# Moving the rounded high-half weight copies of project_block from the Vector engine to the Scalar engine

A Trainium2 kernel in raw Bass, reviewed for correctness before it was run.

## The reference

~~~python
import math
import numpy as np
import jax
import jax.numpy as jnp
from jax import lax
D_MODEL = 1024
BATCH = 1
SEQ = 512
DEPTH = 1
CHUNK = 64
EPS = 1e-6
ADA_PARTS = 6
M_HEADS = 4
M_HEAD_DIM = 256
M_WIDTH = M_HEADS * M_HEAD_DIM
CONV_WIDTH = 4
F_BIAS_LO = 3.0
F_BIAS_HI = 6.0
D_HEADS = 4
D_QK_DIM = 128
D_V_DIM = 2 * D_QK_DIM
D_QK_WIDTH = D_HEADS * 2 * D_QK_DIM
D_V_WIDTH = D_HEADS * D_V_DIM
Q_BLOCK = 128
IN_WIDTH = 2 * M_WIDTH + M_WIDTH + M_WIDTH + 2 * M_HEADS + 2 * D_QK_WIDTH + D_V_WIDTH + 2 * D_MODEL
P_HEADS = 8
N_KEYS = 128
N_EXPERTS = N_KEYS * N_KEYS
P_TOPK = 16
P_QUERY_DIM = 256
P_HALF = P_QUERY_DIM // 2
P_TOKEN_BLOCK = 128
kernel_name = "hybrid_mlstm_diffattn_peer_block"
def rms_norm(x, gain):
    xf = x.astype(jnp.float32)
    y = xf * lax.rsqrt(jnp.mean(xf * xf, axis=-1, keepdims=True) + EPS)
    return (y * gain.astype(jnp.float32)).astype(x.dtype)
def lambda_init(layer):
    return 0.8 - 0.6 * math.exp(-0.3 * layer)
def causal_depthwise_conv(x, w, b):
    y = lax.conv_general_dilated(
        x, w[:, None, :].astype(x.dtype), window_strides=(1,),
        padding=[(CONV_WIDTH - 1, 0)], dimension_numbers=("NWC", "WIO", "NWC"),
        feature_group_count=x.shape[-1])
    return y + b.astype(x.dtype)
def mlstm_chunkwise(q, k, v, log_i, log_f):
    B, H, S, Dh = q.shape
    nc = S // CHUNK
    def to_chunks(t):
        return jnp.moveaxis(t.reshape(B, H, nc, CHUNK, *t.shape[3:]), 2, 0)
    causal = jnp.tril(jnp.ones((CHUNK, CHUNK), dtype=bool))
    def step(carry, inp):
        C, n, m = carry
        qb, kb, vb, lib, lfb = inp
        b = jnp.cumsum(lfb, axis=-1)
        a = b + m[..., None]
        d = jnp.where(causal, b[..., :, None] - b[..., None, :] + lib[..., None, :], -jnp.inf)
        m_t = jnp.maximum(a, jnp.max(d, axis=-1))
        w_inter = jnp.exp(a - m_t)
        s = jnp.einsum("bhtd,bhsd->bhts", qb, kb) * jnp.exp(d - m_t[..., None])
        num = jnp.einsum("bhts,bhsd->bhtd", s, vb) + w_inter[..., None] * jnp.einsum("bhvk,bhtk->bhtv", C, qb)
        den = jnp.sum(s, axis=-1) + w_inter * jnp.einsum("bhk,bhtk->bht", n, qb)
        h = num / jnp.maximum(jnp.abs(den), jnp.exp(-m_t))[..., None]
        m_new = m_t[..., -1]
        g_prev = jnp.exp(b[..., -1] + m - m_new)
        g_s = jnp.exp(b[..., -1:] - b + lib - m_new[..., None])
        C_new = g_prev[..., None, None] * C + jnp.einsum("bhs,bhsv,bhsk->bhvk", g_s, vb, kb)
        n_new = g_prev[..., None] * n + jnp.einsum("bhs,bhsk->bhk", g_s, kb)
        return (C_new, n_new, m_new), h
    init = (jnp.zeros((B, H, Dh, Dh), jnp.float32),
            jnp.zeros((B, H, Dh), jnp.float32),
            jnp.zeros((B, H), jnp.float32))
    xs = (to_chunks(q), to_chunks(k), to_chunks(v), to_chunks(log_i), to_chunks(log_f))
    _, hs = lax.scan(step, init, xs)
    return jnp.moveaxis(hs, 0, 2).reshape(B, H, S, Dh)
def diff_attention(q, k, v, lam):
    B, S, H, _, dqk = q.shape
    nqb = S // Q_BLOCK
    scale = dqk ** -0.5
    key_chunk = jnp.arange(S) // CHUNK
    q_blocks = jnp.moveaxis(q.reshape(B, nqb, Q_BLOCK, H, 2, dqk), 1, 0)
    def block(args):
        qb, blk = args
        q_chunk = (blk * Q_BLOCK + jnp.arange(Q_BLOCK)) // CHUNK
        mask = key_chunk[None, :] <= q_chunk[:, None]
        s = jnp.einsum("bqhcd,bkhcd->bhcqk", qb, k).astype(jnp.float32) * scale
        p = jax.nn.softmax(jnp.where(mask, s, -jnp.inf), axis=-1)
        a = p[:, :, 0] - lam * p[:, :, 1]
        return jnp.einsum("bhqk,bkhd->bqhd", a.astype(v.dtype), v)
    out = lax.map(block, (q_blocks, jnp.arange(nqb)))
    return jnp.moveaxis(out, 0, 1).reshape(B, S, H, v.shape[-1])
def hybrid_mixer(h, lam_init, w_in, b_if, conv_w, conv_b, m_head_gain, lam_q1, lam_k1, lam_q2, lam_k2,
                 d_head_gain, w_br_m, w_br_d, w_out):
    B, S, _ = h.shape
    proj = h @ w_in
    sizes = (2 * M_WIDTH, M_WIDTH, M_WIDTH, 2 * M_HEADS, D_QK_WIDTH, D_QK_WIDTH, D_V_WIDTH, D_MODEL, D_MODEL)
    m_qk, m_v, m_o, m_if, d_q, d_k, d_v, g_m, g_d = jnp.split(proj, np.cumsum(sizes)[:-1].tolist(), axis=-1)
    m_qk = jax.nn.silu(causal_depthwise_conv(m_qk, conv_w, conv_b))
    mq, mk = jnp.split(m_qk, 2, axis=-1)
    def heads(t):
        return t.reshape(B, S, M_HEADS, M_HEAD_DIM).transpose(0, 2, 1, 3).astype(jnp.float32)
    gate_pre = (m_if + b_if).astype(jnp.float32).transpose(0, 2, 1)
    log_i = gate_pre[:, :M_HEADS]
    log_f = jax.nn.log_sigmoid(gate_pre[:, M_HEADS:])
    cell = mlstm_chunkwise(heads(mq), heads(mk) * (M_HEAD_DIM ** -0.5), heads(m_v), log_i, log_f)
    cell = cell.transpose(0, 2, 1, 3).astype(h.dtype)
    y_m = rms_norm(cell, m_head_gain.reshape(M_HEADS, M_HEAD_DIM)).reshape(B, S, M_WIDTH) * jax.nn.sigmoid(m_o)
    f32 = jnp.float32
    lam = (jnp.exp(jnp.sum(lam_q1.astype(f32) * lam_k1.astype(f32)))
           - jnp.exp(jnp.sum(lam_q2.astype(f32) * lam_k2.astype(f32))) + lam_init)
    att = diff_attention(d_q.reshape(B, S, D_HEADS, 2, D_QK_DIM),
                         d_k.reshape(B, S, D_HEADS, 2, D_QK_DIM),
                         d_v.reshape(B, S, D_HEADS, D_V_DIM), lam)
    y_d = rms_norm(att, d_head_gain.reshape(D_HEADS, D_V_DIM)).reshape(B, S, D_V_WIDTH) * (1.0 - lam_init)
    merged = jax.nn.sigmoid(g_m) * (y_m @ w_br_m) + jax.nn.sigmoid(g_d) * (y_d @ w_br_d)
    return merged @ w_out
def peer_ffn(h, w_query, sub_keys, expert_u, expert_v):
    T, D = h.shape
    qry = (h @ w_query).reshape(T, P_HEADS, 2, P_HALF)
    scores = jnp.einsum("thcd,hcnd->thcn", qry, sub_keys).astype(jnp.float32)
    s_top, i_top = lax.top_k(scores, P_TOPK)
    cand_s = (s_top[:, :, 0, :, None] + s_top[:, :, 1, None, :]).reshape(T, P_HEADS, P_TOPK * P_TOPK)
    cand_i = (i_top[:, :, 0, :, None] * N_KEYS + i_top[:, :, 1, None, :]).reshape(T, P_HEADS, P_TOPK * P_TOPK)
    best_s, best_pos = lax.top_k(cand_s, P_TOPK)
    expert_idx = jnp.take_along_axis(cand_i, best_pos, axis=-1)
    gates = jax.nn.softmax(best_s, axis=-1).astype(h.dtype)
    nb = T // P_TOKEN_BLOCK
    def block(args):
        hb, eb, gb = args
        act = jax.nn.gelu(jnp.einsum("td,thkd->thk", hb, expert_u[eb]), approximate=False)
        return jnp.einsum("thk,thkd->td", act * gb, expert_v[eb])
    out = lax.map(block, (h.reshape(nb, P_TOKEN_BLOCK, D),
                          expert_idx.reshape(nb, P_TOKEN_BLOCK, P_HEADS, P_TOPK),
                          gates.reshape(nb, P_TOKEN_BLOCK, P_HEADS, P_TOPK)))
    return out.reshape(T, D)
def setup_inputs(seed: int = 0) -> dict:
    key = jax.random.key(seed)
    ks = jax.random.split(key, 26)
    f32 = jnp.float32
    def nrm(k, shape, scale):
        return jax.random.normal(k, shape, f32) * scale
    def gain(k, width):
        return 1.0 + nrm(k, (DEPTH, width), 0.05)
    f_bias = jnp.linspace(F_BIAS_LO, F_BIAS_HI, M_HEADS, dtype=f32)
    b_if = jnp.concatenate([nrm(ks[9], (DEPTH, M_HEADS), 0.1),
                            f_bias + nrm(ks[10], (DEPTH, M_HEADS), 0.1)], axis=-1)
    return {
        "x": nrm(ks[0], (BATCH, SEQ, D_MODEL), 1.0),
        "c": nrm(ks[1], (BATCH, D_MODEL), 1.0),
        "w_ada": nrm(ks[2], (DEPTH, D_MODEL, ADA_PARTS * D_MODEL), 0.5 * D_MODEL ** -0.5),
        "b_ada": nrm(ks[3], (DEPTH, ADA_PARTS * D_MODEL), 0.01),
        "g_pre_mix": gain(ks[4], D_MODEL),
        "g_post_mix": gain(ks[5], D_MODEL),
        "g_pre_ffn": gain(ks[6], D_MODEL),
        "g_post_ffn": gain(ks[7], D_MODEL),
        "w_in": nrm(ks[8], (DEPTH, D_MODEL, IN_WIDTH), D_MODEL ** -0.5),
        "b_if": b_if,
        "conv_w": nrm(ks[11], (DEPTH, CONV_WIDTH, 2 * M_WIDTH), CONV_WIDTH ** -0.5),
        "conv_b": nrm(ks[12], (DEPTH, 2 * M_WIDTH), 0.01),
        "m_head_gain": gain(ks[13], M_WIDTH),
        "lam_q1": nrm(ks[14], (DEPTH, D_QK_DIM), 0.1),
        "lam_k1": nrm(ks[15], (DEPTH, D_QK_DIM), 0.1),
        "lam_q2": nrm(ks[16], (DEPTH, D_QK_DIM), 0.1),
        "lam_k2": nrm(ks[17], (DEPTH, D_QK_DIM), 0.1),
        "d_head_gain": gain(ks[18], D_V_WIDTH),
        "w_br_m": nrm(ks[19], (DEPTH, M_WIDTH, D_MODEL), M_WIDTH ** -0.5),
        "w_br_d": nrm(ks[20], (DEPTH, D_V_WIDTH, D_MODEL), D_V_WIDTH ** -0.5),
        "w_out": nrm(ks[21], (DEPTH, D_MODEL, D_MODEL), D_MODEL ** -0.5),
        "w_query": nrm(ks[22], (DEPTH, D_MODEL, P_HEADS * P_QUERY_DIM), D_MODEL ** -0.5),
        "sub_keys": nrm(ks[23], (DEPTH, P_HEADS, 2, N_KEYS, P_HALF), P_HALF ** -0.5),
        "expert_u": nrm(ks[24], (DEPTH, N_EXPERTS, D_MODEL), D_MODEL ** -0.5),
        "expert_v": nrm(ks[25], (DEPTH, N_EXPERTS, D_MODEL), (P_HEADS * P_TOPK) ** -0.5),
    }
def reference(x, c, w_ada, b_ada, g_pre_mix, g_post_mix, g_pre_ffn, g_post_ffn, w_in, b_if, conv_w, conv_b,
              m_head_gain, lam_q1, lam_k1, lam_q2, lam_k2, d_head_gain, w_br_m, w_br_d, w_out,
              w_query, sub_keys, expert_u, expert_v):
    B, S, D = x.shape
    for l in range(DEPTH):
        ada = (jax.nn.silu(c) @ w_ada[l] + b_ada[l])[:, None, :]
        shift1, scale1, gate1, shift2, scale2, gate2 = jnp.split(ada, ADA_PARTS, axis=-1)
        h = rms_norm(x, g_pre_mix[l]) * (1.0 + scale1) + shift1
        y = hybrid_mixer(h, lambda_init(l), w_in[l], b_if[l], conv_w[l], conv_b[l], m_head_gain[l],
                         lam_q1[l], lam_k1[l], lam_q2[l], lam_k2[l], d_head_gain[l],
                         w_br_m[l], w_br_d[l], w_out[l])
        x = x + gate1 * rms_norm(y, g_post_mix[l])
        h = rms_norm(x, g_pre_ffn[l]) * (1.0 + scale2) + shift2
        y = peer_ffn(h.reshape(B * S, D), w_query[l], sub_keys[l], expert_u[l], expert_v[l]).reshape(B, S, D)
        x = x + gate2 * rms_norm(y, g_post_ffn[l])
    return x
_drawn_inputs = setup_inputs
def setup_inputs(seed=0):
    import zlib
    import numpy as np
    out = dict(_drawn_inputs(seed))
    spreads = {}
    factors = {'g_post_ffn': 4.135, 'conv_b': 7.845}
    for name, (base, spread) in spreads.items():
        noise = np.random.default_rng([zlib.crc32(name.encode()), seed]).standard_normal(out[name].shape)
        drawn = base * np.exp(spread * noise) if base else spread * noise
        out[name] = jnp.asarray(drawn.astype(out[name].dtype))
    for name, factor in factors.items():
        out[name] = (out[name] * factor).astype(out[name].dtype)
    return out
~~~

## The kernel before

This version passed the check below.

Parts that the change does not touch are left out, as marked.

~~~python
import math
from contextlib import ExitStack
import numpy as np
import concourse.bass as bass
from concourse import mybir
F32 = mybir.dt.float32
F32R = mybir.dt.float32r
U32 = mybir.dt.uint32
ALU = mybir.AluOpType
ACT = mybir.ActivationFunctionType
AX_X = mybir.AxisListType.X
P = 128
D = 1024
T = 512
KD = D // P
NT = T // P
EPS = 1e-6
HEADS = 4
DH = 256
DQK = 128
CHUNK = 64
CONV = 4
PH = 8
NK = 128
TOPK = 16
HALVES = 2
GC = 256
LAM_INIT = 0.8 - 0.6 * math.exp(-0.3 * 0)
NEG = -3.0e38
C_QK, C_MV, C_MO, C_IF = 0, 2 * D, 3 * D, 4 * D
C_DQ = C_IF + 2 * HEADS
C_DV, C_GM, C_GD = C_DQ + 2 * D, C_DQ + 3 * D, C_DQ + 4 * D
R_BADA, R_GPREMIX, R_GPOSTMIX, R_GPREFFN, R_GPOSTFFN, R_CONVB, R_C, NROWS_A = 0, 48, 56, 64, 72, 80, 96, 104
R_CONVW, R_MGAIN, R_DGAIN, NROWS_B = 0, 64, 72, 80
def wait(eng, sem, value):
    if isinstance(value, int) and value <= 0:
        return
    eng.wait_ge(sem, value)
def pairs(eng, count, peel, peel_last=False):
    first, end = int(peel), count - int(peel_last)
    if peel:
        yield 0
    if end == first + 1:
        yield first
    elif end > first:
        with eng.Fori(first, end) as it:
            yield it
    if peel_last and count > first:
        yield count - 1
def settled(eng, value):
    return value if isinstance(value, int) else eng.snap(value)
HBUF = 4
BEGUN, BEGUN_K = 2, 7
class Alloc:
# ... lines 55 to 62 left out
    def sb(self, name, shape, dt=F32):
        return self.stack.enter_context(self.nc.sbuf_tensor(f"{self.tag}_{name}", shape, dt))
    def ps(self, name, shape, dt=F32):
        return self.stack.enter_context(self.nc.psum_tensor(f"{self.tag}_{name}", shape, dt))
    def sem(self, name):
        Alloc.sems.append(self.nc.alloc_semaphore(f"{self.tag}_{name}"))
# ... lines 69 to 71 left out
def recycle_semaphores(nc, keep):
    nc.clear_and_free_semaphores([sem for sem in Alloc.sems if sem not in keep])
    nc.all_engine_barrier()
    Alloc.sems = []
# ... lines 76 to 79 left out
def ada_columns(eng_sum, w_cols, silu_c, acc, step_done, count0, late=None):
    for k in range(KD):
        if late is not None and k == KD // 2:
            eng_sum.wait_ge(late, 16)
        if k == 0:
# ... lines 85 to 90 left out
def head_block(nc, con, slots, A, x_src, hi, lo):
    PAIRS_OF, LAST = [(p, KD // 2 + p) for p in range(KD // 2)], KD // 2 - 1
    ROWS_OF = [*PAIRS_OF[0], *(pair[0] for pair in PAIRS_OF[1:])]
    w_ada_of = lambda g: A["w_ada"][g].rearrange("p (k n) -> p k n", k=KD)
    with Alloc(nc, "head") as al:
# ... lines 96 to 117 left out
        acc_step, row_done, row_kept, summed_up, ada_done, scale_done, lam_in, lam_prod, lam_sum, lam_exp, lam_done = map(
            al.sem, ("acc_step", "row_done", "row_kept", "summed_up", "ada_done", "scale_done", "lam_in", "lam_prod", "lam_sum",
                     "lam_exp", "lam_done"))
        summed, meaned, powed, normed, act_normed, turned, modded, hi_done, lo_done, w_hi, w_lo = map(
            al.sem, ("summed", "meaned", "powed", "normed", "act_normed", "turned", "modded", "hi_done", "lo_done",
                     "w_hi", "w_lo"))
        block = al.block()
        def rows(eng, dst, r, src, n, sem):
            eng.dma_start(dst[r:r + n, :], src.rearrange("(r p) -> r p", p=P)).then_inc(sem, 16)
        @block.sync
        def _(sp):
# ... lines 129 to 240 left out
        def _(act):
# ... lines 242 to 251 left out
            def keep_row(i):
                act.wait_ge(row_done, i + 1)
                if i >= 2:
                    act.wait_ge(summed_up, 1 if i < 4 else i - 2)
                act.activation(row[i % 2][:], ps_row[0:1, 0:GC], ACT.Copy).then_inc(row_kept, 1)
            keep_row(0)
            for t in range(NT):
# ... lines 259 to 265 left out
            for t in range(NT // 2, NT):
                act.activation(x[:, t], x[:, t], ACT.Copy, scale=rstd[:, t:t + 1]).then_inc(act_normed, 1)
            def split_hi(s):
                act.wait_ge(slots.landed[s], 16)
                act.activation(slots.whi[s][:], slots.raw[s][:], ACT.Copy).then_inc(w_hi, 1)
            keep_row(2)
            for p in range(LAST + 1):
# ... lines 273 to 281 left out
                for k in (2 * p, 2 * p + 1):
# ... lines 283 to 286 left out
                    act.activation(hi[:, k], ps[k % 4][:], ACT.Identity, bias=con.ada[:, k:k + 1],
                                   scale=con.scale_a[:, k:k + 1]).then_inc(hi_done, 1)
        @block.vector
        def _(dve):
            dve.wait_ge(a_turned, 1)
# ... lines 292 to 302 left out
            def split_lo(s):
                dve.wait_ge(w_hi, s + 1)
                dve.tensor_tensor(slots.wlo[s][:], slots.raw[s][:], as_f32(slots.whi[s][:]),
                                  ALU.subtract).then_inc(w_lo, 1)
# ... lines 307 to 358 left out
def project_block(nc, tag, slots, sections, make, ada=None, following=None, before=1, parts=False, begun=(), begun_k=0, closing=None,
                  between=None, third_here=False, third_next=False):
    with Alloc(nc, tag) as al:
        raw, landed, base = slots.raw, slots.landed, 16 * slots.loads
# ... lines 363 to 366 left out
        part_hi, part_lo = al.sem("part_hi"), al.sem("part_lo")
        w_hi, w_lo, units = al.sem("w_hi"), al.sem("w_lo"), al.sem("units")
        freed = [al.sem(f"freed{i}") for i in range(4)]
        al.freed, al.banks = freed, bank
# ... lines 371 to 386 left out
        def _(sp):
            if between:
                between[2](sp)
            for kind, groups, load, operand, gb, ub, per in plan:
                for it in range(groups // 2):
                    for s in range(2):
                        if gb + it > 0 and not (third_here and gb + 2 * it + s == 2):
                            src = load(sp, it, s)
                            wait(sp, w_lo, gb + 2 * it + s - 1 - before)
                            sp.dma_start(raw[s][:], src).then_inc(landed[s], 16)
                        n = gb + 2 * it + s - 1 - (from_group if ada else 0)
                        if ada and 0 <= n < to_group - from_group:
                            wait(sp, acc_step, KD * n)
                            col = ada0 * P + n * GC
                            sp.dma_start(ada_w[:], w_ada[col // GC].rearrange("p (k n) -> p k n", k=KD)).then_inc(ada_in, 16)
            if following:
                sp.wait_ge(w_lo, g0 - 1 - before)
                sp.dma_start(raw[0][:], following(sp, 0, 0)).then_inc(landed[0], 16)
            if ada and g0 == to_group:
                n = to_group - from_group - 1
                sp.wait_ge(acc_step, KD * n)
                col = ada0 * P + n * GC
                sp.dma_start(ada_w[:], w_ada[col // GC].rearrange("p (k n) -> p k n", k=KD)).then_inc(ada_in, 16)
            if following:
                sp.wait_ge(w_lo, g0 - before)
                sp.dma_start(raw[1][:], following(sp, 0, 1)).then_inc(landed[1], 16)
            if third_next:
                sp.wait_ge(w_lo, g0 + 1 - before)
                sp.dma_start(raw[0][:], following(sp, 1, 0)).then_inc(landed[0], 16)
        @block.gpsimd
        def _(pool):
            if between:
                between[3](pool)
            for kind, groups, load, operand, gb, ub, per in plan:
                for it in pairs(pool, groups // 2, gb == 0):
                    for s in range(2):
                        if isinstance(it, int) and gb + 2 * it + s < ahead:
                            continue
                        pool.wait_ge(w_hi, gb + 2 * it + s + 1 - before)
                        pool.tensor_tensor(wlo[s][:], raw[s][:], as_f32(whi[s][:]), ALU.subtract).then_inc(w_lo, 1)
            if following:
                pool.wait_ge(w_hi, g0 + 1 - before)
                pool.tensor_tensor(wlo[0][:], raw[0][:], as_f32(whi[0][:]), ALU.subtract).then_inc(w_lo, 1)
        @block.tensor
        def _(pe):
# ... lines 432 to 437 left out
            for sec, (kind, groups, load, operand, gb, ub, per) in enumerate(plan):
                if between and between[0] == sec:
                    between[1](pe)
                for it in pairs(pe, groups // 2, gb == 0):
                    for s in range(2):
                        group = gb + 2 * it + s if isinstance(it, int) else KD
                        if group >= ahead:
                            pe.wait_ge(w_lo, gb + 2 * it + s + 1 - before)
                        xh, xl = operand(s)
                        for c in range(per):
                            b = (s * per + c) % 4
                            use = (ub + s * per + c) // 4 + it * (2 * per // 4)
                            wait(pe, freed[b], use)
                            ks = range(KD)
                            if group == 0 and c < len(begun):
                                ks = range(begun_k, KD)
                            for k in ks:
                                if parts and group == before and c == 0 and k % 2 == 0:
                                    if k < KD - 2:
                                        pe.wait_ge(part_lo, k // 2 + 1)
                                    else:
                                        pe.wait_ge(w_lo, 1)
                                if kind != "N":
                                    cs = slice(c * P, (c + 1) * P)
                                    ops = ((whi[s][:, k, cs], xh[:, k, :]), (whi[s][:, k, cs], xl[:, k, :]),
                                           (wlo[s][:, k, cs], xh[:, k, :]))
                                    out = bank[b][:]
                                else:
                                    ts = slice(c * P, (c + 1) * P)
                                    ops = ((xh[:, k, ts], whi[s][:, k, :]), (xh[:, k, ts], wlo[s][:, k, :]),
                                           (xl[:, k, ts], whi[s][:, k, :]))
                                    out = bank[b][:, 0:GC]
                                for n, (a, m) in enumerate(ops):
                                    mm = pe.matmul(out, a, m, start=(k == 0 and n == 0), stop=(k == KD - 1 and n == 2))
                            mm.then_inc(units, 1)
                            if ada and begun and from_group == 0 and group == 1 and c == 0:
                                ada_sums(0, 0)
                        if ada and from_group <= gb < to_group and not (begun and from_group == 0 and group == 0):
                            ada_sums(gb - from_group + 2 * it + s, s)
            if closing:
                pe.wait_ge(w_lo, g0 + 1 - before)
                for b in range(2):
                    pe.wait_ge(freed[b], u0 // 4)
                closing(pe, bank[0:2])
        def view(eng):
            for sec, (kind, groups, load, operand, gb, ub, per) in enumerate(plan):
                for it in pairs(eng, groups // 2, True, sec == len(plan) - 1):
                    for s in range(2):
                        first = ub + (2 * it + s) * per
                        last_group = isinstance(it, int) and gb + 2 * it + s + 1 == g0
                        ready = isinstance(it, int) and gb + 2 * it + s + 1 < ahead
                        group = gb + 2 * it + s if isinstance(it, int) else KD
                        if eng is nc.vector and third_here and group == 0:
                            eng.wait_ge(landed[0], base + 32)
                            eng.wait_ge(units, per)
                            eng.tensor_copy(whi[0][:], raw[0][:]).then_inc(w_hi, 1)
                        elif eng is nc.vector and not ready and not (third_here and group == 1) and (following or not last_group):
                            o = 1 - s
                            eng.wait_ge(landed[o], base + 16 * (gb // 2 + it + s + 1))
                            wait(eng, units, first)
                            eng.tensor_copy(whi[o][:], raw[o][:]).then_inc(w_hi, 1)
                        if ada and from_group <= gb < to_group and eng is nc.vector:
                            n = gb - from_group + 2 * it + s
                            eng.wait_ge(ada_in, 16 * (n + 1))
                            wait(eng, summed_up, n - 1)
                            ada_columns(eng, ada_w, con.silu_c, acc[s][:], acc_step, KD * n)
                        for c in range(per):
                            b = (s * per + c) % 4
                            yield sec, it, s, c, first + c, bank[b], freed[b]
        @block.vector
        def _(dve):
            if parts:
                dve.wait_ge(landed[before], base + 16)
            for n, part in enumerate(pieces):
                hi_sem, lo_sem = (part_hi, part_lo) if n < len(pieces) - 1 else (w_hi, w_lo)
                hi, lo, src = whi[before][:, part], wlo[before][:, part], raw[before][:, part]
                dve.tensor_copy(hi, src).then_inc(hi_sem, 1)
                dve.wait_ge(hi_sem, n + 1 if hi_sem is part_hi else 1)
                dve.tensor_tensor(lo, src, as_f32(hi), ALU.subtract).then_inc(lo_sem, 1)
            empty_vector(dve, view(dve), units)
            if ada:
                n = 2 * (to_group - from_group)
                dve.wait_ge(summed_up, to_group - from_group)
                dve.tensor_tensor(con.ada[:, ada0:ada0 + n], ps_ada[:, 0:n], con.cols_a[:, ada0:ada0 + n],
                                  ALU.add).then_inc(ada_done, 1)
                if ada0 + n == 6 * KD:
                    dve.wait_ge(ada_done, 1)
                    dve.scalar_tensor_tensor(out=con.scale_b[:], in0=con.ada[:, 32:40], scalar=1.0,
                                             in1=con.cols_a[:, R_GPREFFN:R_GPREFFN + 8], op0=ALU.add, op1=ALU.mult)
                    for dst, gain, gate in ((con.gate_a, R_GPOSTMIX, 16), (con.gate_b, R_GPOSTFFN, 40)):
                        dve.tensor_tensor(dst[:], con.ada[:, gate:gate + 8], con.cols_a[:, gain:gain + 8], ALU.mult)
        @block.scalar
        def _(act):
            empty_scalar(act, view(act), units)
    return bank[0:2]
def w_group(w, col0, step=GC):
    v = columns(w)
    def load(sp, it, s):
        return v[:, :, bass.ds(settled(sp, col0 + it * 2 * GC + s * step), GC)]
    return load
BRANCH_K, OUT_K, NEXT_K = 6, 6, 2
def begin_branch(pe, c, ks, bank, slots, y_hi, y_lo):
    cs = slice(c * P, (c + 1) * P)
    for k in ks:
        ops = ((slots.whi, y_hi), (slots.whi, y_lo), (slots.wlo, y_hi))
        for n, (a, m) in enumerate(ops):
            pe.matmul(bank[c][:], a[0][:, k, cs], m[:, k, :], start=(k == 0 and n == 0), stop=False)
class Aside:
    GROUPS, UNITS = 4, 8
    def __init__(self, al, slots, load, hT, dst, bank):
# ... lines 548 to 551 left out
        self.hi_done, self.lo_done, self.unit_done, self.unit_kept = map(
            al.sem, ("aside_hi_done", "aside_lo_done", "unit_done", "unit_kept"))
    def loads(self, sp, following):
        for g in range(2, self.GROUPS + 2):
            wait(sp, self.lo_done, 2 * (g - 2))
            src = self.load(sp, g // 2, g % 2) if g < self.GROUPS else following(sp, 0, g % 2)
            sp.dma_start(self.slots.raw[g % 2][:], src).then_inc(self.slots.landed[g % 2], 16)
    def split_hi(self, act, g, part):
        ks = slice(part * KD // 2, (part + 1) * KD // 2)
        if part == 0:
            act.wait_ge(self.slots.landed[g % 2], self.base + 16 * (g // 2 + 1))
            wait(act, self.unit_done, 2 * (g - 1))
        act.activation(self.whi[g % 2][:, ks], self.slots.raw[g % 2][:, ks], ACT.Copy).then_inc(self.hi_done, 1)
    def split_lo(self, dve, g, part):
        ks = slice(part * KD // 2, (part + 1) * KD // 2)
# ... lines 567 to 581 left out
    def keep(self, act, u):
        act.wait_ge(self.unit_done, u + 1)
        act.activation(self.dst[:, u], self.bank[:], ACT.Copy).then_inc(self.unit_kept, 1)
def mlstm_inputs_block(nc, con, slots, A, hT, qk, v, out_gate, gates, begun):
    w = A["w_in"][0]
    ROWS_OF = ((0, 0), (32, HEADS))
# ... lines 588 to 603 left out
    def make(al):
# ... lines 605 to 609 left out
        for n in ("zeroed", "landed", "cut", "done"):
            g[n] = al.sem(f"gate_{n}")
        def vector(dve, units_of, units):
            dve.wait_ge(g["landed"], 32)
            dve.tensor_copy(g["hi"][:], g["raw"][:]).then_inc(g["cut"], 1)
# ... lines 615 to 640 left out
        def scalar(act, units_of, units):
            for sec, it, s, c, u, bank, freed in units_of:
                if sec == 0:
                    act.wait_ge(freed, it + 1)
                    act.activation(qk[:, bass.ds(4 * it + 2 * s + c, 1), :], acc[c][:].rearrange("p (a t) -> p a t", a=1),
                                   ACT.Silu).then_inc(silu_done, 1)
                elif sec == 2:
                    act.wait_ge(units, u + 1)
                    act.activation(out_gate[:, bass.ds(4 * it + 2 * s + c, 1), :],
                                   bank[:].rearrange("p (a t) -> p a t", a=1), ACT.Sigmoid).then_inc(freed, 1)
        return vector, scalar
    op = lambda s: hT
    project_block(nc, "proj_m", slots, [("T", 8, w_group(w, C_QK), op), ("N", 4, w_group(w, C_MV), op),
                                 ("T", 4, w_group(w, C_MO), op)], make,
                  following=w_group(w, C_GM), before=1, parts=True, begun=begun, begun_k=BEGUN_K,
                  ada=(con, A, 16, 8, 16), between=(2, gate_products, load_gates, zero_gates), third_here=True)
def mlstm_block(nc, con, slots, load, hT, sg, following, qk, v, out_gate, pre, y_hi, y_lo):
    H = HEADS
    steps = [(h, i) for h in range(H) for i in range(NT)]
    N, LATE = len(steps), 5
    HI_AT = {0: (2, 0), 1: (2, 1), 5: (3, 0), 6: (3, 1), 11: (4, 0), 13: (4, 1)}
    LO_AT = {1: (2, 0), 2: (2, 1), 6: (3, 0), 7: (3, 1), 12: (4, 0), 14: (4, 1)}
    FILL = [0, 1, 2, 4, 5, 6, 8, 9, 10, 12, 16, 17]
    HALF_AT = {n: (2 + i // 2, i % 2) for i, n in enumerate(FILL)}
    KEEP_AT = {n: u for n, (u, half) in HALF_AT.items() if half == 1}
# ... lines 666 to 668 left out
    with Alloc(nc, "mlstm") as al:
# ... lines 670 to 694 left out
        def _(sp):
            aside.loads(sp, following)
        @block.scalar
        def _(act):
# ... lines 699 to 706 left out
            for h in range(H):
                act.wait_ge(gb_done, h + 1)
                act.activation(gb[:, h], ps_n[h][:], ACT.Copy).then_inc(gb_kept, 1)
            aside.keep(act, 1)
            act.wait_ge(col_done, 1)
            act.activation(floor[:], ps_t[:, NT * H:2 * NT * H].rearrange("p (t h) -> p t h", h=H),
                           ACT.Exp).then_inc(floor_done, 1)
            for n in range(N + LATE):
# ... lines 715 to 724 left out
                for c in range(2):
                    for h in behind(n, 4 + c):
                        act.wait_ge(tmp_done, 2 * h + c + 1)
                        act.activation(y_hi[:, 2 * h + c], tmp[:, c], ACT.Copy).then_inc(hi_done, 1)
                if n in KEEP_AT:
                    aside.keep(act, KEEP_AT[n])
# ... lines 731 to 745 left out
        def _(pe):
# ... lines 747 to 767 left out
            for n in range(N + LATE):
# ... lines 769 to 785 left out
                for c in range(2):
                    for h in behind(n, 2 + c):
# ... lines 788 to 795 left out
                        if h == H - 1:
                            pe.wait_ge(aside.lo_done, 2 * aside.GROUPS)
                            pe.wait_ge(lo_done, BRANCH_K)
                            begin_branch(pe, c, range(BRANCH_K), ps_s, slots, y_hi, y_lo)
        @block.vector
        def _(dve):
            dve.wait_ge(act_pre, 3)
# ... lines 803 to 880 left out
    return ps_s
def gated_branch_block(nc, tag, slots, load, y, sg, merged, following, begun, m_hl=None, ada=None, closing=None):
    done = {}
    def begin_output(pe, bank):
# ... lines 885 to 891 left out
    def make(al):
        prod = [al.sb(f"prod{i}", [P, T]) for i in range(2)]
        added, m_hi_done, m_lo_done, sig_done = map(al.sem, ("added", "m_hi_done", "m_lo_done", "sig_done"))
        done["m_lo"] = m_lo_done
        def vector(dve, units_of, units):
            for sec, it, s, c, u, bank, freed in units_of:
                ch = 4 * it + 2 * s + c
                dve.wait_ge(units, u + 1)
                dve.wait_ge(sig_done, ch + 1)
                if m_hl is None:
                    dve.tensor_tensor(merged[:, ch], bank[:], sg[:, ch], ALU.mult).then_inc(freed, 1)
                else:
# ... lines 904 to 912 left out
        def scalar(act, units_of, units):
            for ch in range(KD):
                act.activation(sg[:, ch], sg[:, ch], ACT.Sigmoid).then_inc(sig_done, 1)
            for unit in units_of:
                pass
        return vector, scalar
    return project_block(nc, tag, slots, [("T", 4, load, lambda s: y)], make, ada, following, begun=begun,
                         begun_k=BRANCH_K, closing=begin_output if m_hl else closing, parts=True, third_next=m_hl is not None)
def attention_inputs_block(nc, con, slots, A, hT, qk, v, begun):
    w = A["w_in"][0]
    def make(al):
        def vector(dve, units_of, units):
            for sec, it, s, c, u, bank, freed in units_of:
                if sec == 1:
# ... lines 927 to 929 left out
        def scalar(act, units_of, units):
            for sec, it, s, c, u, bank, freed in units_of:
                if sec == 0:
                    act.wait_ge(units, u + 1)
                    act.activation(qk[:, bass.ds(4 * it + 2 * s + c, 1), :],
                                   bank[:].rearrange("p (a t) -> p a t", a=1), ACT.Copy).then_inc(freed, 1)
        return vector, scalar
    op = lambda s: hT
    project_block(nc, "proj_d", slots, [("T", 8, w_group(w, C_DQ), op), ("N", 4, w_group(w, C_DV), op)], make,
                  (con, A, 32, 0, 8), w_group(w, C_GD), begun=begun, begun_k=NEXT_K)
def attention_block(nc, con, slots, load, hT, sg, following, qk, v, y_hi, y_lo):
    scale = DQK ** -0.5
    steps = [(h, j) for h in range(HEADS) for j in range(NT)]
    N = len(steps)
    HI_AT = {4 * g - 4 + part: (g, part) for g in range(1, 5) for part in range(2)}
    LO_AT = {4 * g - 3 + part: (g, part) for g in range(1, 5) for part in range(2)}
    COUNTS = [2] * 13 + [1] * 6
    QUARTERS = [range(sum(COUNTS[:n]), sum(COUNTS[:n + 1])) for n in range(N + 3)]
    KEEP_AT = {n: q // 4 for n in range(N + 3) for q in QUARTERS[n] if q % 4 == 3}
    def ended(n):
        return [(steps[n - 1 - c][0], c) for c in range(2) if 0 <= n - 1 - c < N and steps[n - 1 - c][1] == NT - 1]
    with Alloc(nc, "attn") as al:
# ... lines 952 to 968 left out
        def _(sp):
            aside.loads(sp, following)
        @block.tensor
        def _(pe):
# ... lines 973 to 1021 left out
        def _(act):
            def norm(n):
                w = (steps[n][1] + 1) * P
                act.wait_ge(at_done, n + 1)
                wait(act, o_done, n)
                act.activation(awt[:, 0:w], ps_t[:, 0:w], ACT.Copy).then_inc(awt_done, 1)
                if n + 1 in KEEP_AT:
                    aside.keep(act, KEEP_AT[n + 1])
# ... lines 1030 to 1033 left out
            for n in range(N + 3):
# ... lines 1035 to 1044 left out
                if 1 <= n <= N:
                    norm(n - 1)
                elif n in KEEP_AT:
                    aside.keep(act, KEEP_AT[n])
                for h, c in ended(n - 1):
                    act.wait_ge(tr_done, 2 * h + c + 1)
                    gain = con.cols_b[:, R_DGAIN + 2 * h + c:R_DGAIN + 2 * h + c + 1]
                    act.activation(y_hi[:, 2 * h + c], ps_y[:], ACT.Copy, scale=gain).then_inc(hi_done, 1)
        @block.gpsimd
        def _(pool):
            for n in range(N):
                pool.wait_ge(ms_done, n + 1)
                wait(pool, y_done, n - 1)
                pool.tensor_tensor(rstd[n % 2][:], ms[n % 2][:], con.pow_half[:, 0:1], ALU.pow).then_inc(pow_done, 1)
        @block.vector
        def _(dve):
            def maxima(n):
# ... lines 1062 to 1112 left out
def finish_block(nc, con, slots, A, m_hl, y, x, late_w, x_src, x1, hi, lo, begun):
    units_of = [(t, g) for g in range(4) for t in (0, 1)] + [(2, 0), (3, 0)] + [(t, g) for t in (2, 3) for g in range(1, 4)]
    LAST = [max(i for i, u in enumerate(units_of) if u[0] == t) for t in range(NT)]
    NORMS = [(0, 0), (0, 1), (1, 0), (1, 1), (0, 2), (1, 2), (0, 3), (1, 3)]
    U = len(units_of)
# ... lines 1118 to 1120 left out
    with Alloc(nc, "fin") as al:
# ... lines 1122 to 1134 left out
        freed, x_in = [al.sem(f"freed{i}") for i in range(4)], [al.sem(f"x_in{i}") for i in range(NT)]
        (w_hi, w_lo, units, sq_done, diag_done, spread, row_done, sum_done, ms_done, pow_done, x1_done, ss2_done,
         turner_done, turned, modded, high_done, low_done, back, h0_kept, stored) = map(al.sem, (
             "w_hi", "w_lo", "units", "sq_done", "diag_done", "spread", "row_done", "sum_done", "ms_done", "pow_done",
             "x1_done", "ss2_done", "turner_done", "turned", "modded", "high_done", "low_done", "back", "h0_kept",
             "stored"))
        cut_hi, cut_lo = al.sem("cut_hi"), al.sem("cut_lo")
        PIECES = [slice(k, k + 2) for k in range(0, KD, 2)]
# ... lines 1143 to 1228 left out
        def _(act):
            def split_hi(n):
                act.wait_ge(landed[n % 2], base + 16 * (n // 2 + 1))
                dst = w_hi_of[n] if n < 4 else slots.whi[0]
                if n == 4:
                    act.wait_ge(units, units_of.index((3, 0)) + 1)
                act.activation(dst[:], raw[n % 2][:], ACT.Copy).then_inc(w_hi, 1)
            def keep_row(n):
                act.wait_ge(spread, n + 1)
                row = row_a if n < 2 else con.row_b
                act.activation(row[:, n % 2 * 512:(n % 2 + 1) * 512], ps_row[:], ACT.Copy).then_inc(row_done, 1)
            def square_unit(i):
                t, g = units_of[i]
# ... lines 1242 to 1258 left out
            for n, ks in enumerate(PIECES):
                act.activation(w_hi_of[1][:, ks], raw[1][:, ks],
                               ACT.Copy).then_inc(cut_hi if n < len(PIECES) - 1 else w_hi, 1)
            for i in range(U):
                square_unit(i)
# ... lines 1264 to 1278 left out
                if U - 3 <= i < U - 1:
                    half = i - U + 3
                    act.wait_ge(back, half + 1)
                    act.activation(con.h0[:, half * 512:(half + 1) * 512], ps_x[:], ACT.Copy).then_inc(h0_kept, 1)
            modulate(2)
            square_tile(3)
            modulate(3)
        @block.vector
        def _(dve):
            def diagonals(n):
# ... lines 1289 to 1293 left out
            def split_lo(n):
                dve.wait_ge(w_hi, n)
                dst, src = (w_lo_of[n], w_hi_of[n]) if n < 4 else (slots.wlo[0], slots.whi[0])
                dve.tensor_tensor(dst[:], raw[n % 2][:], as_f32(src[:]), ALU.subtract).then_inc(w_lo, 1)
# ... lines 1298 to 1334 left out
            for n, ks in enumerate(PIECES):
                dve.wait_ge(*((cut_hi, n + 1) if n < len(PIECES) - 1 else (w_hi, 1)))
                dve.tensor_tensor(w_lo_of[1][:, ks], raw[1][:, ks], as_f32(w_hi_of[1][:, ks]),
                                  ALU.subtract).then_inc(cut_lo if n < len(PIECES) - 1 else w_lo, 1)
# ... lines 1339 to 1422 left out
U_RING, R_STEPS, G_STEPS, G_TOK = 4, 12, 16, 8
TD = T - P
ND = TD // P
SLOTS = PH * TOPK
ROWS = 4
NEXP = NK
class Routing:
# ... lines 1430 to 1444 left out
    def search(self, dve, h, piece):
# ... lines 1446 to 1448 left out
        if piece == 0:
# ... lines 1450 to 1452 left out
            op.then_inc(self.found, 1)
        elif piece == 1:
            dve.wait_ge(self.found, 4 * h + 1)
            for x, top, ix in each:
                op = dve.max_index(out=ix[:, lo8], in_max=top[:, lo8], in_values=sc[:, x, :])
            op.then_inc(self.found, 1)
        elif piece == 2:
            dve.wait_ge(self.found, 4 * h + 2)
            for x, top, ix in each:
# ... lines 1462 to 1473 left out
HC = PH * HALVES
PIECES, LATE_HEADS = 4, 2
def query_block(nc, con, slots, ring, A, hT, qry, keys, rt, uhi, ulo, cut_hi, cut_lo, begun):
    with Alloc(nc, "query") as al:
# ... lines 1478 to 1484 left out
        freed = [al.sem(f"freed{i}") for i in range(4)]
        keys_in, w_hi, w_lo, units, turned, keys_kept, scored = map(al.sem, (
            "keys_in", "w_hi", "w_lo", "units", "turned", "keys_kept", "scored"))
        load = w_group(A["w_query"][0], 0)
        block = al.block()
# ... lines 1490 to 1501 left out
        def _(pool):
            for g in range(1, PH):
                pool.wait_ge(w_hi, g)
                pool.tensor_tensor(wlo[g % 2][:], raw[g % 2][:], as_f32(whi[g % 2][:]), ALU.subtract).then_inc(w_lo, 1)
        @block.tensor
        def _(pe):
            def group(g):
                s = g % 2
                if g > 0:
# ... lines 1511 to 1522 left out
            def scores(h):
                for c in range(HALVES):
                    pe.wait_ge(freed[(2 * h + c) % 4], h // 2 + 1)
                for q in range(2):
# ... lines 1527 to 1531 left out
                    mm.then_inc(scored, 1)
            group(0)
            pe.wait_ge(keys_in, 32)
            for q in range(4):
# ... lines 1536 to 1538 left out
            for g in range(1, PH):
                group(g)
                if g == 1:
                    pe.wait_ge(keys_kept, 4)
# ... lines 1543 to 1545 left out
        def _(act):
            def keep_scores(h):
                for q in range(2):
                    act.wait_ge(scored, 2 * h + q + 1)
                    wait(act, rt.searched, h - 1)
                    act.activation(rt.sc[h % 2][:, 4 * q:4 * q + 4, :], ps[2 * (h % 2) + q][:],
                                   ACT.Copy).then_inc(rt.kept, 1)
            for g in range(PH):
                if g + 1 < PH:
                    act.wait_ge(landed[(g + 1) % 2], base + 16 * ((g + 1) // 2 + 1))
                    wait(act, units, 2 * g)
                    act.activation(whi[(g + 1) % 2][:], raw[(g + 1) % 2][:], ACT.Copy).then_inc(w_hi, 1)
                for c in range(2):
                    b = (2 * g + c) % 4
                    act.wait_ge(units, 2 * g + c + 1)
                    act.activation(qry[:, 2 * g + c, :], bank[b][:], ACT.Copy).then_inc(freed[b], 1)
                if g > 0:
                    keep_scores(g - 1)
                if g == PH - 2:
                    act.wait_ge(ring.u_in[0], 16)
                    act.activation(uhi[0][:], ring.tile[0].rearrange("p (k n) -> p k n", k=KD), ACT.Copy).then_inc(cut_hi, 1)
            keep_scores(PH - 1)
        @block.vector
        def _(dve):
            for q in range(4):
# ... lines 1571 to 1578 left out
class Gathered:
# ... lines 1580 to 1597 left out
    def weigh(self, act, r):
        act.wait_ge(self.dot_done, r + 1)
        act.activation(self.raw[:, r:r + 1], self.dots[:, r:r + 1], ACT.Gelu).then_inc(self.raw_done, 1)
        act.wait_ge(self.raw_done, r + 1)
        act.activation(self.coef[:, r:r + 1], self.raw[:, r:r + 1], ACT.Copy,
                       scale=self.gate[:, r:r + 1]).then_inc(self.coef_done, 1)
    def add(self, dve, r):
# ... lines 1605 to 1612 left out
PAIR_BLOCKS = (0, 0, 1, 16), (16, 1, 4, 8), (40, 4, 8, 4), (56, 8, 16, 1)
PAIRS = 64
N_SEARCH = LATE_HEADS * PIECES
N_ROUTE = N_SEARCH + NT * R_STEPS
N_MID, N_HOT = 4, TD // G_TOK
N_HOT0 = N_ROUTE + N_MID
N_TAIL = NEXP - N_HOT0 - N_HOT
LAST_FLUSH = [N_HOT0 + N_HOT + 3 * i + 1 for i in range(4)]
FIRST_LOADS = N_HOT0 + N_HOT + 14
def slots_of_steps():
    inside = [[] for n in range(NEXP)]
    r = 0
    for n in range(N_SEARCH + R_STEPS + 4, NEXP):
        if (n < N_ROUTE and n % 4 == 0) or N_ROUTE <= n < N_HOT0 or (N_HOT0 <= n < N_HOT0 + N_HOT and n % 2 == 0) or (n >= N_HOT0 + N_HOT and n % 4 != 3):
            inside[n].append(r)
            r += 1
# ... lines 1629 to 1636 left out
IN_AT, OUT_AT = slots_of_steps()
RING = U_RING
G_RUN = 4 * 8 * G_TOK
def experts_block(nc, con, ring, hot, hot_all, stage, early, got, rt, A, hT, acts, gmat, x1, dst, vhi, vlo, cut_hi, cut_lo):
    u = A["expert_u"]
    with Alloc(nc, "xin") as al:
# ... lines 1643 to 1689 left out
        END = NEXP - 7
        block = al.block()
        assert N_TAIL > 0 and N_TAIL % 4 == 0
        STAGES, RANKS = 10, 9
        closed, summed = al.sem("closed"), al.sem("summed")
        @block.sync
        def _(sp):
# ... lines 1697 to 1712 left out
            for n in range(NEXP):
                every(n)
                if N_HOT0 <= n < N_HOT0 + N_HOT:
                    gates((n - N_HOT0) // G_STEPS, (n - N_HOT0) % G_STEPS)
                elif n in LAST_FLUSH:
                    flush(N_HOT // G_STEPS - 1, 1, LAST_FLUSH.index(n))
                elif n == FIRST_LOADS:
                    sp.wait_ge(g_done, 2 * N_HOT)
                    for h in range(2):
                        sp.wait_ge(flushed[h], 64 * (N_HOT // G_STEPS))
                    sp.dma_start(g4[0], gmat[0].rearrange("b j x -> j b x")).then_inc(g_in[0], 16)
                elif n == FIRST_LOADS + 2:
                    for m in range(4):
                        sp.wait_ge(kept[m], 16)
# ... lines 1727 to 1822 left out
        def _(act):
            def cut(n):
                act.wait_ge(landed[n % U_RING], 16 * (n // U_RING + 1))
                wait(act, u_done, n - 1)
                act.activation(uhi[n % 2][:], cut_of[n % U_RING], ACT.Copy).then_inc(hi_done, 1)
            def rounded(n):
                s = n % RING
                act.wait_ge(v_in[s], 16 * (n // RING + 1))
                wait(act, used, n - RING + 1)
                act.activation(vhi[s][:], v[s], ACT.Copy).then_inc(vhi_done, 1)
                act.wait_ge(wt_done, n + 1)
                act.activation(whi[s][:], wt[n % 2][:], ACT.Copy).then_inc(whi_done, 1)
            def every(n):
                if n < NEXP - 1:
# ... lines 1837 to 1847 left out
            def gates(gi, q):
                m = G_STEPS * gi + q
                for b in range(2):
# ... lines 1851 to 1854 left out
                    act.activation(stage[q // 8][:, :, t0:t0 + 4], ps_g[b].rearrange("p t i -> p i t"),
                                   ACT.Copy).then_inc(staged, 1)
            for n in range(NEXP):
                every(n)
# ... lines 1859 to 2116 left out
def build_program(nc, A, out):
    Alloc.sems = []
    x1 = nc.dram_tensor("x1_scratch", (T, D), F32, kind="Internal").ap()
    acts = nc.dram_tensor("act_scratch", (NK * NK, TD), F32, kind="Internal").ap()
    gmat = nc.dram_tensor("gate_scratch", (NK // 4, TD // (8 * G_TOK), NK, G_RUN), F32, kind="Internal").ap()
# ... lines 2122 to 2131 left out
NAMES = ["x", "c", "w_ada", "b_ada", "g_pre_mix", "g_post_mix", "g_pre_ffn", "g_post_ffn", "w_in", "b_if", "conv_w",
         "conv_b", "m_head_gain", "lam_q1", "lam_k1", "lam_q2", "lam_k2", "d_head_gain", "w_br_m", "w_br_d", "w_out",
         "w_query", "sub_keys", "expert_u", "expert_v"]
def kernel(**inputs):
# ... lines 2136 to 2139 left out
    for name in NAMES:
# ... lines 2141 to 2147 left out
        views[name] = nc.dram_tensor(f"in_{name}", a.shape, mybir.dt.from_np(a.dtype), kind="ExternalInput").ap()
    rows = np.concatenate([np.asarray(inputs[name])[0] for name in ("expert_u", "expert_v")], axis=1)
    arrays["in_expert_rows"] = rows
    views["expert_rows"] = nc.dram_tensor("in_expert_rows", rows.shape, mybir.dt.from_np(rows.dtype),
                                          kind="ExternalInput").ap()
    out = nc.dram_tensor("out", inputs["x"].shape, F32, kind="ExternalOutput").ap()
# ... lines 2154 to 2157 left out
~~~

## The change

Each projection splits its fp32 weight groups into a rounded high half `whi` and a remainder `wlo`, so that three float32r matmuls approach fp32 accuracy. The change issues the full-group `whi` copies on the Scalar engine as `activation(..., ACT.Copy)` instead of a Vector `tensor_copy`. This relieves the Vector engine, which also empties banks, runs the convolution and forms the ada sums. The waits on `landed` and `units` are kept, GpSimd still computes `wlo`, and the opening group taken in pieces stays on Vector.

~~~diff
--- before.py
+++ after.py
@@ -486,17 +486,17 @@
                         first = ub + (2 * it + s) * per
                         last_group = isinstance(it, int) and gb + 2 * it + s + 1 == g0
                         ready = isinstance(it, int) and gb + 2 * it + s + 1 < ahead
                         group = gb + 2 * it + s if isinstance(it, int) else KD
-                        if eng is nc.vector and third_here and group == 0:
+                        if eng is nc.scalar and third_here and group == 0:
                             eng.wait_ge(landed[0], base + 32)
                             eng.wait_ge(units, per)
-                            eng.tensor_copy(whi[0][:], raw[0][:]).then_inc(w_hi, 1)
-                        elif eng is nc.vector and not ready and not (third_here and group == 1) and (following or not last_group):
+                            eng.activation(whi[0][:], raw[0][:], ACT.Copy).then_inc(w_hi, 1)
+                        elif eng is nc.scalar and not ready and not (third_here and group == 1) and (following or not last_group):
                             o = 1 - s
                             eng.wait_ge(landed[o], base + 16 * (gb // 2 + it + s + 1))
                             wait(eng, units, first)
-                            eng.tensor_copy(whi[o][:], raw[o][:]).then_inc(w_hi, 1)
+                            eng.activation(whi[o][:], raw[o][:], ACT.Copy).then_inc(w_hi, 1)
                         if ada and from_group <= gb < to_group and eng is nc.vector:
                             n = gb - from_group + 2 * it + s
                             eng.wait_ge(ada_in, 16 * (n + 1))
                             wait(eng, summed_up, n - 1)
~~~

## The check

The check is the build for the chip, then a run in the instruction-level simulator with its race detector on. The run must end, and the outputs must be finite and agree with the reference within bounds. The ways it can end:

A. it passes
B. a data race: two accesses to the same memory (SBUF, PSUM or DRAM) that nothing orders, a PSUM bank conflict among them
C. a semaphore race: a wait that different increments can meet, or an increment or clear that is not ordered with a wait and can change what the wait sees
D. deadlock or hang: instructions wait on each other for ever, whether the build finds the cycle, the simulator stops, or the run times out
E. NaN or inf turns up in an output or on the way
F. wrong values: finite, but they differ from the reference by more than the check allows
G. a read of memory that was never written or still holds another tile's data, or an access out of bounds
H. the build refuses the kernel: no space, an operand or instruction that the hardware rules do not allow, or a check of the builder such as low-precision accumulation
I. the chip stops the program with an error

## The review, before the run

**Who increments `w_hi` (least trusted).** With `parts=True`, the Vector block still opens with the pieces of group `before`. The last piece uses `(w_hi, w_lo)`: `dve.tensor_copy(hi, src).then_inc(hi_sem, 1)`, then `dve.wait_ge(hi_sem, n + 1 if hi_sem is part_hi else 1)`, then the subtract. Previously every `w_hi` increment came from Vector, so program order fixed that `w_hi >= 1` meant the last piece. Now the first increment is Vector's and the rest are Scalar's.

**What orders Scalar's first copy after the pieces.** In `proj_m` (`parts=True, third_here=True, before=1`), Scalar reaches its copy at group 0 before it yields any unit. Its waits are `landed[0] >= base + 32` and `units >= per`, that is 2.

- The third load was issued by the preceding block, so `landed` carries nothing from the pieces.
- PE group 0 lies below `ahead`, which must be 2 here for the piecewise waits to make sense, so it takes no `w_lo` wait.
- `freed` use is 0, so `wait` emits nothing. With `begun_k=7`, the two units are only 2 x 1 x 3 = 6 matmuls.

Nothing in this chain passes through the Vector pieces. Scalar's increment can therefore bring `w_hi` to 1 while the fourth piece's copy is pending. Vector's `w_hi >= 1` is then met by the wrong increment, and its subtract may read `whi[1]` before its own copy has landed. The Trainium skill's VectorE page says a same-engine read after write does need that semaphore.

**`w_lo` inherits the problem.** GpSimd's group 2 waits `w_hi >= 2`. Before, the second increment followed Vector's last subtract in program order, so the `w_lo` increment from GpSimd came after the one from Vector. Now two increments can be Vector's last high copy and Scalar's copy, with Vector's last subtract still running. PE waits `w_lo >= 1` at k = 6 of group 1; either Vector's or GpSimd's increment can meet it.

**The gated branches.** They repeat the pattern at group 1: `landed[0] >= base + 32` and `units >= 2`. SP's group-2 load waits `w_lo >= 2-1-1 = 0`, so it is free to start at once. The eight leading sigmoids only delay Scalar; they do not order it. `proj_d` has no pieces, so its `w_hi` stays on one engine.

**Likely timing.** The four pieces take roughly 3 to 4 µs. Scalar needs six matmuls plus about 1.9 µs for 2048 elements per partition. The usual arrival order may be right, so values may come out correct, but that margin is not a dependency.

**Checked and found safe.**
- Totals: each removed increment is replaced by one under the same conditions, so no count is short.
- `whi` reuse: `units >= first` still means the preceding group, which used slot `o`, has finished. The group-0 case waits for `per` units.
- `raw` reuse: SP waits on `w_lo`, which follows GpSimd's wait for `w_hi`, except for the ambiguity above.
- Generator use: all three visible `scalar` consumers iterate `units_of`, including the empty loop in the gated branch, so the copies are emitted.
- Deadlock: Scalar at group g needs PE's group g-1. That needs banks from earlier groups, which need from Scalar only earlier results already issued. There is no cycle.
- Numerics and legality: the same SBUF tiles and `ACT.Copy` into `slots.whi` already appear in `head_block`. Shapes are unchanged and no new PSUM access arises.

The decisive point is a semaphore threshold that unordered increments from two engines can satisfy. A detector that follows only the observed order might pass it or report the dependent `whi` access instead.

Chances: A 13%, B 12%, C 67%, D 3%, E 1%, F 2%, G 1%, H 1%, I 0%.

Forecast: C.

## The result

The version failed with a semaphore race.

~~~text
SemaphoreRace: DVE (I-1213) waits for semaphore $147 proj_m_w_hi >= 1, which can be met by Activation (I-1640) (incremented it to 1) and also by DVE (I-1211) (incremented it to 2): on hardware the wait may pass after either.
~~~

## The repair

A later version passed the same check. Against the failing version:

~~~diff
--- before.py
+++ after.py
@@ -522,18 +522,20 @@
                                   ALU.add).then_inc(ada_done, 1)
                 if ada0 + n == 6 * KD:
                     dve.wait_ge(ada_done, 1)
                     dve.scalar_tensor_tensor(out=con.scale_b[:], in0=con.ada[:, 32:40], scalar=1.0,
                                              in1=con.cols_a[:, R_GPREFFN:R_GPREFFN + 8], op0=ALU.add, op1=ALU.mult)
                     for dst, gain, gate in ((con.gate_a, R_GPOSTMIX, 16), (con.gate_b, R_GPOSTFFN, 40)):
                         dve.tensor_tensor(dst[:], con.ada[:, gate:gate + 8], con.cols_a[:, gain:gain + 8], ALU.mult)
         @block.scalar
         def _(act):
+            if parts:
+                act.wait_ge(w_lo, 1)
             empty_scalar(act, view(act), units)
     return bank[0:2]
 def w_group(w, col0, step=GC):
     v = columns(w)
     def load(sp, it, s):
         return v[:, :, bass.ds(settled(sp, col0 + it * 2 * GC + s * step), GC)]
     return load
 BRANCH_K, OUT_K, NEXT_K = 6, 6, 2
 def begin_branch(pe, c, ks, bank, slots, y_hi, y_lo):
~~~

## Why

**The fault.** `w_hi` gained a second producer with nothing to order it against the first. `proj_m` calls `project_block` with `parts=True`, `before=1` and `third_here=True`. Vector still opens with the pieces of group 1. The last piece does `dve.tensor_copy(hi, src).then_inc(hi_sem, 1)` on `w_hi`, waits for `w_hi >= 1`, then subtracts.

The changed lines in `view` put the other `w_hi` increments on Scalar. Before the change those copies came later in Vector's own stream, so the first `w_hi` increment could only be the last piece's.

**How the message comes about.**
- After the change, the only Vector increment and the only Vector wait on `w_hi` visible in this block belong to the last piece. These fit I-1211 and I-1213.
- Scalar's first `w_hi` increment in this block is the group-0 copy under `eng is nc.scalar and third_here and group == 0`. It fits I-1640, which "incremented it to 1".
- That copy waits for `landed[0] >= base + 32` and `units >= 2`. The two units are PE's group 0, whose visible waits have no link to the pieces of group 1.
- In the run, Scalar's increment arrived first (1) and Vector's second (2). The threshold 1 was thus reached before Vector's own increment had been counted.

Scalar's copy writes `whi[0]` and the last piece writes `whi[1]`, so those two writes do not overlap. What breaks is the meaning of the count.

**The repair.** The two lines that matter are `if parts:` and `act.wait_ge(w_lo, 1)`, placed ahead of `empty_scalar`. They work because the first `w_lo` increment can then only be Vector's:
1. Until Scalar passes the new wait, `w_hi` receives only Vector's single increment and stops at 1.
2. GpSimd's first subtract, for group 2, waits for 2+1-1 = 2, so it cannot run and cannot increment `w_lo`.
3. The first `w_lo` increment is therefore the one on Vector's last subtract, which comes after Vector's `w_hi` wait.

So Vector's wait is met only by its own copy, and Scalar's increments begin at 2. PE's `pe.wait_ge(w_lo, 1)` likewise has one possible source. This adds a real dependency, so it cures the fault rather than silencing the check. It adds no cycle: the pieces stand first in the Vector block and wait only for `landed[before]` and their own semaphores.

The wait holds back Scalar's whole stream, not just the first copy. In `gated_branch_block` the sigmoids wait too. A wait directly before Scalar's first copy should order the same pair; not run.

**What has nothing to do with it.** The swap of `tensor_copy` for `activation(..., ACT.Copy)` as an operation, and the thresholds on `landed` and `units`, which are unchanged. The surrounding context lines of the repair are untouched.

**Not settled.** The message names only `proj_m`. By the code, the gated branches have the same pattern, with Scalar's first copy at group 1, but no separate report shows it. The second ambiguity, where GpSimd could meet PE's `w_lo >= 1` while Vector's last subtract is unfinished, also follows from the code and was not reported. Nothing shows that a wrong value was computed in the failing run.

## On a chip

It could do harm: the last subtract may read part of `whi[1]` before the copy has landed, and PE could take `wlo[1]` too early if GpSimd's increment meets its wait. The first rests on the Trainium skill's VectorE page, which reports stale same-engine reads when no semaphore holds back the next instruction; the second rests on the code. No chip run is shown.

## The review in hindsight

The review was right. The deciding step was to ask who increments `w_hi` after the change, and then to go through Scalar's waits one by one: "Nothing in this chain passes through the Vector pieces." That led to the exact wait and both increments that the tool named.

One passage is weak: "The usual arrival order may be right". The message shows the opposite order, with Scalar at 1 and Vector at 2. The estimate put "3 to 4 µs" for the pieces against "six matmuls plus about 1.9 µs" as though both sides started together, and gave the matmuls no time. The code fixes no common start: Vector begins on `landed[before]`, while Scalar depends on `landed[0]` and PE's group 0. The review did say that this margin is no dependency, so the forecast did not rest on it.

Its extension to the gated branches and to `w_lo` follows from the code but was not confirmed by the message.

## What to carry to other kernels

When some increments of a semaphore move to another engine, list every producer left and check each wait threshold against all of them, starting with the lowest. A count that was unambiguous because one in-order engine made every increment can become ambiguous with two that nothing orders, even if the totals and the buffers' own conditions are unchanged. One way to restore the order is a wait, ahead of the later producer's first increment, on an event that only the earlier producer can have caused and that comes after its own increment and the wait on it; show that no other increment can reach that event's count first, as with `w_lo >= 1` here, and check the semaphores that depend on the first one in the same way.
